# A change to a kernel

A Trainium2 kernel in raw Bass. Each change is traced through the code before it is run; then its result is given, and at the end why.

## The inputs

From the reference program:

~~~python
D_MODEL = 1024
BATCH = 1
SEQ = 1024
DEPTH = 1
ML_H = 4
ML_HD = D_MODEL // 8
ML_W = ML_H * ML_HD
ML_CONV = 4
ML_CHUNK = 64
ATT_H = 8
ATT_KV = 2
ATT_HD = 64
ATT_W = ATT_H * ATT_HD
WINDOW = 128
ATT_BLOCK = WINDOW
ROPE_THETA = 10000.0
MIX_W = ML_W + ATT_W
IN_COLS = 4 * ML_W + 2 * ML_H + ATT_W + 2 * ATT_KV * ATT_HD
D_FF = 2816
FFN_CONV = 3
N_MOD = 6
RMS_EPS = 1e-6
HEAD_DIM = 64
N_Q_HEADS = 8
N_KV_HEADS = 2
Q_PER_KV = N_Q_HEADS // N_KV_HEADS
ATTN_WIDTH = N_Q_HEADS * HEAD_DIM
KV_WIDTH = N_KV_HEADS * HEAD_DIM
ROPE_PAIRS = HEAD_DIM // 4
Q_BLOCK = 128
POOL_WINDOWS = (2, 4, 8, 16)
N_POOL_GROUPS = len(POOL_WINDOWS)
POOL_WIDTH = D_MODEL - ATTN_WIDTH
POOL_GROUP_DIM = POOL_WIDTH // N_POOL_GROUPS
MIX_WIDTH = ATTN_WIDTH + POOL_WIDTH
IN_WIDTH = ATTN_WIDTH + 2 * KV_WIDTH + POOL_WIDTH
D_FF_2 = ((8 * D_MODEL // 3 + 255) // 256) * 256
GRID_W = 64
EPS = 1e-6
_drawn_inputs = setup_inputs
def setup_inputs(seed=0):
    out = dict(first_inputs(seed))
    for name, value in second_inputs(seed + 1).items():
        if name != "x":
            out[name + "_2"] = value
    return out
def setup_inputs(seed=0):
    import zlib
    import numpy as np
    out = dict(_drawn_inputs(seed))
    spreads = {}
    factors = {'pre_mix_g': 3.751,
     'ml_conv_b': 8.0,
     'ml_i_b': 200.0,
     'ml_norm_g': 7.46,
     'attn_sinks': 8.0,
     'attn_norm_g': 4.042,
     'post_mix_g': 3.787,
     'pre_ffn_g': 2.773,
     'ffn_conv_b': 6.994,
     'post_ffn_g': 3.962,
     'norm1_g_2': 2.774,
     'q_norm_g_2': 8.0,
     'k_norm_g_2': 8.0,
     'pool_b_2': 6.442,
     'pool_scale_2': 3.127,
     'norm2_g_2': 7.709}
    for name, (base, spread) in spreads.items():
        noise = np.random.default_rng([zlib.crc32(name.encode()), seed]).standard_normal(out[name].shape)
        drawn = base * np.exp(spread * noise) if base else spread * noise
        out[name] = __import__('jax').numpy.asarray(drawn.astype(out[name].dtype))
    for name, factor in factors.items():
        out[name] = (out[name] * factor).astype(out[name].dtype)
    return out
~~~

## The kernel

This version passes the check below. Parts that the changes do not touch are left out, as marked.

~~~python
import math
from contextlib import ExitStack
import concourse.bass as bass
from concourse import mybir
F32 = mybir.dt.float32
F32R = mybir.dt.float32r
ALU = mybir.AluOpType
ACT = mybir.ActivationFunctionType
AX = mybir.AxisListType
P = 128
D = 1024
T = 1024
DK = D // P
NB = T // P
HALF = 512
FF = 2816
FT = FF // P
# ... lines 18 to 55 left out
    def half(self, mul=1, add=0):
        return At(self.off // 2, self.i, self.per // 2).val(mul, add)
# ... lines 58 to 69 left out
        self.eng, self.sem, self.n, self.box = eng, sem, start[0], start
# ... lines 71 to 74 left out
    def wait(self, back=0):
# ... lines 76 to 80 left out
def block_kernel(nc, a, out):
    ctx = ExitStack()
    with ctx:
# ... lines 84 to 86 left out
        def sem(name):
            if name not in sems:
                sems[name] = cleared.pop() if cleared else ctx.enter_context(nc.semaphore(name))
            return sems[name]
# ... lines 91 to 101 left out
        identF = sb("identF", [P, P])
# ... lines 103 to 146 left out
        ps = [ctx.enter_context(nc.psum_tensor(f"ps{i}", [P, T], F32)) for i in range(4)]
        up, down = ps[0:2], ps[2:4]
# ... lines 149 to 174 left out
        def split_hi_half(act, w, part, gate, n, done):
            cols_ = slice(part * HALF, (part + 1) * HALF)
# ... lines 177 to 183 left out
        def split_lo_half(dve, w, part, ready, n, done):
            cols_ = slice(part * HALF, (part + 1) * HALF)
# ... lines 186 to 238 left out
        def half(h):
            return slice(h * HALF, (h + 1) * HALF)
# ... lines 241 to 295 left out
        xt = ar(0, DK, T)
# ... lines 297 to 374 left out
            def pe(self, pe):
                if self.rounds == 2:
                    for k in range(DK):
                        pe.wait_ge(self.sq_done, k + 1)
                        sum_squares(self.sums[1], cbuf[:, k % 2, :], k == 0, k == DK - 1).then_inc(self.sum_done, 1)
# ... lines 380 to 418 left out
        with nc.Block("setup") as block:
# ... lines 420 to 472 left out
            def _(pe):
# ... lines 474 to 482 left out
                def turn(k):
                    if k >= 2:
                        pe.wait_ge(x_copied, k - 1)
                    for b in range(NB):
                        if k == 0 and b % 4 == 0:
                            pe.wait_ge(s_x[b // 4], 16)
                        mm = nc.tensor.transpose(down[k % 2][:, b * P:(b + 1) * P], xin[:, b, k * P:(k + 1) * P],
                                                 identF[:, :])
                    mm.then_inc(x_turned, 1)
# ... lines 492 to 734 left out
        LATE = len(late_row)
# ... lines 736 to 923 left out
        def in_dve(dve):
# ... lines 925 to 971 left out
            for t in range(N_IN):
# ... lines 973 to 997 left out
                for m in late_at(t):
# ... lines 999 to 1004 left out
                    add_ada_row(late_acc[seg % 2], late_row[m % LATE], k).then_inc(late_added, 1)
                for seg in late_closed(t - 2):
                    dve.wait_ge(late_reduced, seg + 1)
                    modulate(ADA_FIRST + seg, down[1][:, seg * DK:(seg + 1) * DK]).then_inc(late_done, 1)
# ... lines 1009 to 1015 left out
        def in_pool(pool):
# ... lines 1017 to 1022 left out
            def query(n):
                t = n + 2
                c, hi = cbuf[:, t % 4, :], query_hi_of[n % 2]
                pool.wait_ge(query_hi, n + 1)
                nc.gpsimd.tensor_tensor(c.bitcast(F32R), c, hi.bitcast(F32), ALU.subtract).then_inc(query_lo, 1)
# ... lines 1028 to 1076 left out
        c_turned, c_tokens, c_weights, c_values, c_gain = (
            sem("chunk_" + x) for x in ("turned", "tokens", "weights", "values", "gains"))
# ... lines 1079 to 1138 left out
        def chunk_act(act, keys):
            def tokens(c):
# ... lines 1141 to 1146 left out
                nc.scalar.activation(value_tok[c % 2][:, :, 0:P], ps_v, ACT.Copy).then_inc(c_tokens, 1)
# ... lines 1148 to 1171 left out
        def chunk_pe(pe, keys):
            def turn(c):
                if c:
                    pe.wait_ge(c_tokens, c)
                    pe.wait_ge(c_weights, c)
                for h in range(ML_H):
                    if c == 0:
                        pe.wait_ge(up_free, N_IN - 1 + h)
                    nc.tensor.transpose(ps_k[:, h, :], qk[:, 4 + h, tok(c)], identF[:, :])
                    nc.tensor.transpose(ps_v[:, h, :], vt[:, h, tok(c)], identF[:, :])
                    mm = nc.tensor.matmul(ps_s[:, h, :], qk[:, 4 + h, tok(c)], qk[:, h, tok(c)], start=True, stop=True)
                mm.then_inc(c_turned, 1)
# ... lines 1184 to 1312 left out
        def attention(name, full, stage, ka, va, mix=None, following=None):
# ... lines 1314 to 1345 left out
            class Keys:
                def act_key(self, act, g, r):
                    nc.scalar.activation(khh[64 * r:64 * r + 64, g, pad:kn], ka[64 * g:64 * g + 64, :],
                                         ACT.Copy).then_inc(S["keys"], 1)
# ... lines 1350 to 1352 left out
                def turned(self):
                    return down[0][:, :].rearrange("p (c g d) -> p c g d", g=2, d=64)
                def act_values(self, act):
                    act.wait_ge(S["vturned"], 1)
                    nc.scalar.activation(vall[:, pad // P:, :, 64:128], self.turned(), ACT.Copy).then_inc(S["vhi"], 1)
# ... lines 1358 to 1377 left out
                def pe(self, pe):
                    for c in range(NB):
                        mm = nc.tensor.transpose(down[0][:, c * P:(c + 1) * P], va[:, c * P:(c + 1) * P], identF[:, :])
                    mm.then_inc(S["vturned"], 1)
# ... lines 1382 to 1430 left out
            def side(gr):
# ... lines 1432 to 1434 left out
            with nc.Block(name) as block:
# ... lines 1436 to 1499 left out
                def _(act):
# ... lines 1501 to 1518 left out
                    def body(n, more):
                        for e in range(per_n):
# ... lines 1521 to 1529 left out
                            for h in range(2):
                                act.wait_ge(S["turned"], u.val(2, h + 1))
                                nc.scalar.activation(half_of(pths[(e // units) % 2], e, h), half_src(h),
                                                     ACT.Copy).then_inc(S["p_hi"], 1)
# ... lines 1534 to 1550 left out
                    def copy_out(gr):
                        act.wait_ge(S["pv"], gr.val(add=1))
                        ge(act, S["out"], gr)
                        nc.scalar.activation(otmp[0:64, :], ps_o[side(gr)][64:128, :], ACT.Copy).then_inc(S["out_copy"], 1)
# ... lines 1555 to 1560 left out
                def _(pe):
# ... lines 1562 to 1590 left out
                    def turn(n, e):
                        u, sl = unit(n, e), e % 2
                        pe.wait_ge(S["scaled"], u.val(add=1))
                        for h in range(2):
                            ge(pe, S["p_lo"], At(2 * u.off + h, u.i, 2 * u.per), -1)
                            for k in range(4):
                                src = prob[sl][:, (4 * h + k) * P:(4 * h + k + 1) * P] if full else \
                                    prob[sl][:, k * wk + h * P:k * wk + (h + 1) * P]
                                mm = nc.tensor.transpose(ps_t[:, (4 * h + k) * P:(4 * h + k + 1) * P], src,
                                                         identF[:, :])
                            mm.then_inc(S["turned"], 1)
                    def values(gr, g, last, keys=range(nkc)):
# ... lines 1603 to 1608 left out
                        for k in keys:
                            if full:
                                v = vall[:, k, g, :]
                                nc.tensor.matmul(o_, v, pths[g][:, k, :], start=(k == 0), stop=False,
                                                 skip_group_check=True)
# ... lines 1614 to 1636 left out
                    def body(n, more):
                        for e in range(per_n):
# ... lines 1639 to 1653 left out
                            if group_under(n, e) is not None:
                                if full:
                                    part = e % units
# ... lines 1657 to 1769 left out
            def pe(self, pe):
                in_pe(pe)
                self.last_turn = chunk_pe(pe, self.keys)
                pe.wait_ge(c_scaled, NB)
# ... lines 1774 to 1781 left out
        class Mix:
# ... lines 1783 to 1801 left out
            def pool_add(self, pool, pair, h=0):
                total = self.square_of(h, 2 * pair)
                pool.wait_ge(self.squared, 4 * h + 2 * pair + 2)
                nc.gpsimd.tensor_tensor(total, total, self.square_of(h, 2 * pair + 1), ALU.add).then_inc(self.added, 1)
# ... lines 1806 to 1808 left out
            def pe_sum(self, pe, h):
                for pair in range(2):
                    pe.wait_ge(self.added, 2 * h + pair + 1)
# ... lines 1812 to 1847 left out
            def act(self, act):
                def hi(h, j):
                    act.wait_ge(self.product, 4 * h + j - 3)
                    nc.scalar.activation(hhi[:, j, half(h)], qa[:, j - 4, half(h)], ACT.Copy).then_inc(self.op_hi, 1)
                nc.scalar.activation(hhi[:, 3, :], self.tile(3), ACT.Copy).then_inc(self.op_hi, 1)
# ... lines 1853 to 1886 left out
        class OutProjection:
# ... lines 1888 to 1892 left out
            def sp(self, sp):
                sp.wait_ge(self.lead.op_lo, self.lead.lows)
                sp.dma_start(xt, x_park).then_inc(self.back, 16)
                for t in range(4, DK + 4):
                    load(sp, At(self.base + t), tile_source(At(self.base + t)))
            def pe(self, pe):
                norm, base = self.norm, self.base
                self.lead.pe_pair(pe, base, self.u0)
                for t in (2, 3):
                    pe.wait_ge(up_free, self.u0 + t + 1)
                    product(pe, up[t % 2], At(base + t))
                for i in range(4):
                    if i < 2:
                        pe.wait_ge(up_free, self.u0 + 4 + i + 1)
                    pe.wait_ge(lo_done, base + 4 + i + 1 + RAW)
                    product_half(quad[i], base + 4 + i, 0).then_inc(self.first_half, 1)
                product_half(quad[0], base + 4, 1, range(0, 4))
                norm.pe_sums(pe, 0, 0)
                product_half(quad[0], base + 4, 1, range(4, DK)).then_inc(used, 1)
                for i in (1, 2):
                    product_half(quad[i], base + 4 + i, 1).then_inc(used, 1)
                product_half(quad[3], base + 7, 1, range(0, 5))
                if norm.rounds == 2:
                    norm.pe_sums(pe, 1, 0)
                product_half(quad[3], base + 7, 1, range(5, DK)).then_inc(used, 1)
# ... lines 1918 to 1995 left out
        def feed_forward(name, base, y, conv_gelu, lead, norm, tail=None, next_w=None, finish=None):
# ... lines 1997 to 2000 left out
            if tail:
                B = {x: sem(f"{name}_tail_{x}") for x in ("sum", "added", "early_hi", "early_lo")}
            else:
                B = {x: sem(f"{name}_tail_{x}") for x in ("sum", "added")}
# ... lines 2005 to 2018 left out
            def tail_add(dve, n):
                fo, tok = n % DK, half(n // DK)
                dve.wait_ge(B["sum"], n + 1)
                nc.vector.tensor_tensor(y[:, fo, tok], y[:, fo, tok], tail_bank(n), ALU.add).then_inc(B["added"], 1)
# ... lines 2023 to 2070 left out
            def pe_program(pe):
# ... lines 2072 to 2084 left out
                def last_products():
# ... lines 2086 to 2088 left out
                    for n in range(2 * DK):
# ... lines 2090 to 2092 left out
                        else:
                            pe.wait_ge(B["added"], n - 3)
# ... lines 2095 to 2101 left out
                        if n == DK + 1:
                            pe.wait_ge(up_free, u0 + 4 * groups)
                            pe.wait_ge(B["added"], DK)
                        if DK + 1 <= n < DK + 5:
                            finish.pe(pe, n - DK - 1)
                    pe.wait_ge(B["added"], 2 * DK)
                    for b in range(NB // 2, NB):
                        finish.pe(pe, b)
                def tail_products():
                    rows = tail_rows()
                    def part(n, r, ending):
# ... lines 2113 to 2121 left out
                    def bank_free(n):
# ... lines 2123 to 2126 left out
                        elif n < DK + 4:
                            pe.wait_ge(B["added"], n - 7)
                        else:
                            pe.wait_ge(B["added"], n - 3)
# ... lines 2131 to 2145 left out
                    for n in range(DK, 2 * DK):
# ... lines 2147 to 2152 left out
                        else:
                            part(n, 3, False).then_inc(used, 4)
# ... lines 2155 to 2181 left out
            def act_program(act):
# ... lines 2183 to 2202 left out
                def pair_hi(g, k):
                    p = pair_no(g, k // 2)
                    act.wait_ge(F["prod"], p.val(add=1))
                    nc.scalar.activation(hidhi[:, p.off % 4, :], cb(p, 1), ACT.Copy).then_inc(F["phi"], 1)
# ... lines 2207 to 2226 left out
                def tail_operands():
                    nc.scalar.preload_act_table_set(LN_EXP)
                    act.wait_ge(F["plo"], FT)
                    def squares(h, k):
                        act.wait_ge(B["added"], h * DK + k + 1)
# ... lines 2232 to 2266 left out
            def dve_program(dve):
# ... lines 2268 to 2301 left out
                def add_down(g, rows, fos=range(DK)):
                    for fo in fos:
                        if fo == DK - 1:
                            dve.wait_ge(used, rows[1].val(add=1 + RING))
# ... lines 2306 to 2320 left out
                def middle(g):
                    rows = [tile_no(g, 4), tile_no(g, 5)]
# ... lines 2323 to 2342 left out
                def tail_operands():
                    g, rows = At(groups - 1), tail_rows()
# ... lines 2345 to 2353 left out
                    def add(n):
                        if n == 2 * DK - 1:
                            dve.wait_ge(used, next_w + RING)
                            nc.vector.tensor_tensor(y[:, DK - 1, half(1)], y[:, DK - 1, half(1)], tail_bank(n), ALU.add)\
                              .then_inc(B["added"], 1)
# ... lines 2359 to 2414 left out
        norm1_2 = HalfNorm("norm1_2", xt, lambda k: par_col("norm1_g_2", k), None, 0, y=y_ff, y_gain=lambda k: coef_col(3, k),
                           x_in=x_back, x_back=x_back2,
# ... lines 2417 to 2500 left out
        tables, squared, summed, logs, roots, normed, turned, stepped, q_hi, q_lo, passed = (
# ... lines 2502 to 2506 left out
        class SecondInput:
# ... lines 2508 to 2539 left out
            def rotate(self, pe, n):
# ... lines 2541 to 2546 left out
                mm.then_inc(turned, 1)
            def pe(self, pe):
                ffn1.pe(pe)
                norm1_2.pe_quad(pe, T_IN2, ffn1.early)
                for t in range(4, N_IN2):
                    pe.wait_ge(up_free, in2_base + t + 1)
                    w, acc = At(t + T_IN2), up[t % 2]
                    if t < 6:
                        product(pe, acc, w)
                        if t == 4:
                            self.head_sums(pe, 0)
                        else:
                            self.rotate(pe, 0)
                    else:
                        n = t - 5
                        between = {2: lambda n=n: self.head_sums(pe, n), 6: lambda n=n: self.rotate(pe, n)}
                        if t == 9:
                            between[7] = lambda: self.keys.pe(pe)
                        product_by_tiles(pe, acc, w, between, passed if t == 9 else None)
                pe.wait_ge(up_free, in2_base + 8 + 3)
# ... lines 2567 to 2581 left out
            def query_hi(self, act, j):
# ... lines 2583 to 2586 left out
                nc.scalar.activation(self.hi_part(j).bitcast(F32R), self.row_of(5 + j), ACT.Copy).then_inc(q_hi, 1)
            def act(self, act):
                ffn1.act(act)
                act.wait_ge(norm1_2.parked, 32)
                for t in range(N_IN2):
# ... lines 2592 to 2607 left out
                    if t in POOLED2:
# ... lines 2609 to 2615 left out
                        nc.scalar.activation(pool_u[:, g, :], acc, ACT.Copy).then_inc(up_free, 1)
                        act.wait_ge(up_free, in2_base + t + 3)
                        act.sem_inc(pooling.given, 1)
                    else:
                        nc.scalar.activation(self.row_of(t), acc, ACT.Copy).then_inc(up_free, 1)
# ... lines 2621 to 2634 left out
            def head_norm(self, dve, n):
                row = self.row_of(ROPED2[n])
# ... lines 2637 to 2639 left out
            def rope(self, dve, n):
                row = self.row_of(ROPED2[n])
                if n == 0:
                    dve.wait_ge(tables, 32)
                dve.wait_ge(turned, n + 1)
                nc.vector.tensor_tensor(turned_sin2, turned_sin2, sin_t, ALU.mult).then_inc(stepped, 1)
                nc.vector.tensor_tensor(row, row, cos_t, ALU.mult).then_inc(stepped, 1)
                dve.wait_ge(stepped, 3 * n + 2)
                nc.vector.tensor_tensor(row, row, turned_sin2, ALU.add).then_inc(stepped, 1)
            def query_lo(self, dve, j):
                row = self.row_of(5 + j)
                dve.wait_ge(q_hi, j + 1)
                nc.vector.tensor_tensor(row.bitcast(F32R), row, self.hi_part(j), ALU.subtract).then_inc(q_lo, 1)
# ... lines 2653 to 2694 left out
        class Operands:
# ... lines 2696 to 2700 left out
            def hi(self, act, j):
# ... lines 2702 to 2705 left out
                nc.scalar.activation(hhi[:, j, :], self.tile(j), ACT.Copy).then_inc(self.op_hi, 1)
# ... lines 2707 to 2747 left out
        class SecondNorm(HalfNorm):
            def park(self, sp):
                for h in range(2):
# ... lines 2751 to 2755 left out
                    sp.dma_start(x_park[:, :, half(h)], xt[:, :, half(h)]).then_inc(self.parked, 16)
# ... lines 2757 to 2836 left out
        class SplitFeedForward:
            PAIRS = FT
            Q = FT // 2
# ... lines 2840 to 2844 left out
            UNITS = 7 * Q
            def __init__(self, name, base, y, lead, norm, gate_w, val_w, v0, down_w, finish):
                self.base, self.y, self.lead, self.norm, self.finish = base, y, lead, norm, finish
                self.gate_w, self.val_w, self.v0, self.down_w = gate_w, val_w, v0, down_w
                self.F = {x: sem(f"{name}_{x}") for x in (
                    "raw0", "raw1", "wsum", "whi", "wlo", "tsum", "thi", "tlo", "mm", "gate", "first", "copied", "summed", "hsum",
                    "stored", "dload", "dsum", "dstored", "unit0", "unit1", "unit2", "unit3", "hi", "lo", "mm2",
                    "taken", "added", "xadd", "x_in")}
                self.early = None
                over_hi, over_lo = (v[:, :].rearrange("p (k t) -> p k t", t=T) for v in (chunk_work, lead_work))
                self.th, self.tl, self.x_in = sum_hi, sum_lo, over_hi
# ... lines 2856 to 2859 left out
                self.even, self.odd = (v.rearrange("p (a c) -> p a c", a=2)
# ... lines 2861 to 2867 left out
            def wh(self, e):
                return whi[:, (self.base + e // 2) % RING, half(e % 2)]
            def wl(self, e):
                return wlo[:, (self.base + e // 2) % RING, half(e % 2)]
# ... lines 2872 to 2877 left out
            def bank(self, j, z):
                b = (up, down)[j % 2]
# ... lines 2880 to 2884 left out
            def copied(self, eng, n, what):
                eng.wait_ge(self.F["copied"], 4 * n + {"c1": 1, "c7": 2, "c11": 3, "g2": 4}[what])
# ... lines 2887 to 2890 left out
            def added(self, eng, i, n):
                eng.wait_ge(self.F["added"], 4 * (i - 1) + n + 1)
# ... lines 2893 to 2897 left out
                return range(at, at + 1 + extra.get(j, 0))
            def down_slot(self, u):
                return u % 7
            def m_slot(self, u):
                at, h = ((4, 1), (0, 1), (0, 0), (4, 0))[u % 8 // 2]
                k = at + 2 * (u % 2)
                return self.tl[:, k, half(h)], self.tl[:, k + 1, half(h)]
# ... lines 2905 to 2911 stand in the diff
                else:
                    eng.wait_ge(self.F["mm2"], self.multiplied2(u - 8))
            def w_free(self, eng, u):
                if u < 7:
                    eng.wait_ge(self.F["mm"], 7 * (self.PAIRS - 3) + u + 1)
                else:
                    eng.wait_ge(self.F["mm2"], self.multiplied2(u - 7))
            def ends_at(self, u):
                i, q = divmod(u - 7, self.Q)
                return i if q == self.Q - 1 else None
            def row(self, n, h):
                return self.y[:, n, half(h)]
            def out_bank(self, side, n):
                return side[n // 2][:, half(n % 2)]
            def load_pair(self, sp, j):
                s = self.F["raw" + str(j % 2)]
                for t, (w, v0) in enumerate(((self.gate_w, 0), (self.val_w, self.v0))):
                    dst = self.tile_of(j, t).rearrange("p (k c) -> p k c", k=DK)
                    sp.dma_start(dst, columns(w, At(j), v0)).then_inc(s, 16)
            def store_hidden(self, sp, q):
# ... lines 2932 to 2937 left out
                for i, v in ((0, he[:, 1, :]), (1, ho[:, 1, :]), (2, ho[:, 0, :])):
                    sp.dma_start(hid_blocks[i, q], v).then_inc(F["stored"], 16)
                sp.wait_ge(F["hsum"], 4 * q + 4)
                for i, v in ((3, self.tb[0]), (4, self.tb[1]), (5, self.tb[2]), (6, he[:, 0, :])):
                    sp.dma_start(hid_blocks[i, q], v).then_inc(F["stored"], 16)
            def load_down_rows(self, sp, s):
# ... lines 2944 to 2948 left out
                for r, dst in ((2 * q, self.even), (2 * q + 1, self.odd)):
                    src = self.down_w[0][r * P:(r + 1) * P, :].rearrange("p (a c) -> p a c", a=2)[:, :, c0:c0 + 256]
                    sp.dma_start(dst, src).then_inc(self.F["dload"], 16)
            def store_down_sums(self, sp, s):
                q, c0 = s // 2, 256 * (s % 2)
                sp.wait_ge(self.F["dsum"], 4 * s + 4)
                for i, v in ((0, self.even), (2, self.odd)):
                    dst = down_sums[i:i + 2, q, :, c0:c0 + 256].rearrange("a p c -> p a c")
                    sp.dma_start(dst, v).then_inc(self.F["dstored"], 16)
            def load_unit(self, sp, u):
                F, (i, q) = self.F, divmod(u, self.Q)
                kind, at, block = self.DOWN[i]
                if u >= 4:
                    sp.wait_ge(F["lo"], 2 * (u - 4) + 2)
# ... lines 2963 to 2969 left out
            def sp(self, sp):
# ... lines 2971 to 2990 left out
                sp.wait_ge(F["dstored"], 32 * 2 * self.Q)
                sp.wait_ge(F["stored"], 112 * (self.Q - 1))
                for u in range(self.UNITS):
                    if u == 7:
                        self.store_hidden(sp, self.Q - 1)
                    if u == self.Q - 1:
                        sp.wait_ge(F["stored"], 112 * self.Q)
                    self.load_unit(sp, u)
                    if u == self.Q - 1:
                        sp.wait_ge(F["mm"], 7 * (self.PAIRS - 2))
                        sp.dma_start(self.x_in, x_park).then_inc(F["x_in"], 16)
                self.finish.sp(sp)
            def pe_pair(self, pe, j):
                F, n = self.F, j - 2
                for e in range(7):
                    z = (0, 1, 2, 0, 1, 2, 3)[e]
                    pe.wait_ge(F["wlo"], 7 * n + e + 1)
                    if e == 0:
                        if n < 2:
                            pe.wait_ge(F["gate"], n + 1)
                        else:
                            self.copied(pe, n - 2, "c11")
                    elif e == 1 and n >= 2:
                        self.summed(pe, n - 2, "u4")
                    elif e == 2:
# ... lines 3016 to 3019 left out
                    elif e == 3:
                        self.copied(pe, n, "c1")
                    elif e == 4:
                        self.summed(pe, n, "u2")
                    elif e == 5:
                        self.copied(pe, n, "c7")
                    elif e == 6 and n >= 2:
                        self.summed(pe, n - 2, "c12")
                    o, hi, lo = self.bank(j, z), self.wh(e), self.wl(e)
                    fresh = e in (0, 1, 2, 6)
                    for k in range(4):
                        if n == 0 and e in self.T_OF:
                            pe.wait_ge(F["tlo"], self.T_SPLITS.index((self.T_OF[e], k)) + 1)
                        ws = slice(k * P, (k + 1) * P)
                        mhi, mlo = self.operand(e, k)
                        nc.tensor.matmul(o, hi[:, ws], mhi, start=fresh and k == 0, stop=False, skip_group_check=True)
                        nc.tensor.matmul(o, hi[:, ws], mlo, start=False, stop=False, skip_group_check=True)
                        mm = nc.tensor.matmul(o, lo[:, ws], mhi, start=False, stop=(k == 3), skip_group_check=True)
                    mm.then_inc(F["mm"], 1)
            def pe_unit(self, pe, u):
                F, (i, q) = self.F, divmod(u, self.Q)
                side = down if i in (1, 2, 4, 6) else up
                pe.wait_ge(F["lo"], 2 * u + 2)
# ... lines 3043 to 3050 stand in the diff
                        if i == 2:
# ... lines 3052 to 3070 stand in the diff
                        self.added(pe, 5, 3)
# ... lines 3072 to 3080 stand in the diff
                    multiplied(act, At(self.base + e // 2))
                else:
                    act.wait_ge(F["mm"], 7 * (n - 1) + e + 1)
                if e in self.SUM_AT:
                    act.wait_ge(F["wsum"], 4 * n + self.SUM_AT[e])
                else:
                    act.wait_ge(F["raw" + str(j % 2)], 32 * (n // 2 + 1))
                nc.scalar.activation(self.wh(e), self.weight(j, e), ACT.Copy).then_inc(F["whi"], 1)
            def act_sum(self, act, i, k):
                at, h = self.T_AT[i]
                act.wait_ge(self.F["tsum"], 4 * k + 4)
                nc.scalar.activation(self.th[:, at + k, half(h)], kept[:, at + k, half(h)], ACT.Copy).then_inc(self.F["thi"], 1)
# ... lines 3093 to 3096 left out
            def act_second_gate(self, act, j):
# ... lines 3098 to 3100 left out
                nc.scalar.activation(g, g, ACT.Silu).then_inc(F["copied"], 1)
            def act_unit(self, act, u):
# ... lines 3103 to 3105 left out
                nc.scalar.activation(self.wh(self.down_slot(u)), self.sums[s], ACT.Copy).then_inc(F["hi"], 1)
                self.m_free(act, u)
                nc.scalar.activation(self.m_slot(u)[0], shared[:, s * HALF:(s + 1) * HALF], ACT.Copy).then_inc(F["hi"], 1)
            def act_ended(self, act, i):
                if i != 1:
                    return
                for n in range(4):
                    act.wait_ge(self.F["mm2"], self.ended(1, n))
                    nc.scalar.activation(self.row(n, 0), self.out_bank(down, n), ACT.Copy).then_inc(self.F["taken"], 1)
            def act(self, act):
# ... lines 3116 to 3130 left out
                for j in range(2, self.PAIRS):
                    n = j - 2
                    def ahead(e):
                        if j < last:
                            self.act_weight(act, j + 1, e)
                        elif e:
# ... lines 3137 to 3145 left out
                    nc.scalar.activation(self.gate_of(j)[:, half(1)], self.bank(j, 0), ACT.Copy).then_inc(F["copied"], 1)
# ... lines 3147 to 3149 left out
                    nc.scalar.activation(self.val_of(j)[:, half(1)], self.bank(j, 2), ACT.Copy).then_inc(F["copied"], 1)
                    ahead(2)
                    act.wait_ge(F["mm"], 7 * n + 4)
                    nc.scalar.activation(self.gate_of(j)[:, half(0)], self.bank(j, 0), ACT.Silu).then_inc(F["copied"], 1)
# ... lines 3154 to 3156 left out
                for u in range(7, self.UNITS):
                    self.act_ended(act, self.ends_at(u))
                    self.act_unit(act, u)
                self.finish.act(act)
            def dve_weight(self, dve, j, e):
                F, n = self.F, j - 2
                dve.wait_ge(F["whi"], 7 * n + e + 1)
                nc.vector.tensor_tensor(self.wl(e), self.weight(j, e), self.wh(e).bitcast(F32), ALU.subtract).then_inc(F["wlo"], 1)
# ... lines 3165 to 3174 left out
            def dve_product(self, dve, j, h):
                F, n = self.F, j - 2
                if h == 0:
                    self.copied(dve, n, "c11")
                    self.summed(dve, n, "c21")
                    if j % 2 == 0:
                        dve.wait_ge(F["stored"], 112 * (j // 2))
                else:
                    self.copied(dve, n, "g2")
# ... lines 3184 to 3192 left out
            def dve_unit(self, dve, u):
                F, s = self.F, u % 4
                dve.wait_ge(F["hi"], 2 * u + 1)
                e = self.down_slot(u)
                nc.vector.tensor_tensor(self.wl(e), self.sums[s], self.wh(e).bitcast(F32), ALU.subtract).then_inc(F["lo"], 1)
                dve.wait_ge(F["hi"], 2 * u + 2)
                mhi, mlo = self.m_slot(u)
                nc.vector.tensor_tensor(mlo, shared[:, s * HALF:(s + 1) * HALF], mhi.bitcast(F32), ALU.subtract)\
                  .then_inc(F["lo"], 1)
            def dve_ended(self, dve, i):
                F = self.F
                if i is None or i == 0:
                    return
# ... lines 3206 to 3229 stand in the diff
                for i, k in self.T_SPLITS[0:12]:
                    self.dve_sum(dve, i, k)
                for e in range(4):
                    self.dve_weight(dve, 2, e)
                for i, k in self.T_SPLITS[12:]:
                    self.dve_sum(dve, i, k)
# ... lines 3236 to 3239 left out
                for j in range(2, self.PAIRS):
                    n = j - 2
                    g, v = self.gate_of(j), self.val_of(j)
                    def ahead(e):
                        if j < last:
                            self.dve_weight(dve, j + 1, e)
                        elif e:
# ... lines 3247 to 3252 left out
                    self.copied(dve, n, "c1")
# ... lines 3254 to 3262 left out
                    self.copied(dve, n, "c7")
# ... lines 3264 to 3266 left out
                    nc.vector.tensor_tensor(v[:, half(0)], v[:, half(0)], self.bank(j, 2), ALU.add).then_inc(F["summed"], 1)
                    self.dve_product(dve, j, 0)
                    ahead(5)
                    ahead(6)
                self.dve_last_block(dve, last)
                self.dve_product(dve, last, 1)
# ... lines 3273 to 3279 stand in the diff
                pool.wait_ge(self.F[name], n)
            def pool_weights(self, pool, j):
                F, n = self.F, j - 2
                pool.wait_ge(F["raw" + str(j % 2)], 32 * (n // 2 + 1))
                if n:
                    pool.wait_ge(F["wlo"], 7 * n)
# ... lines 3286 to 3300 left out
            def pool_hidden(self, pool, q):
# ... lines 3302 to 3304 left out
                else:
                    self.summed(pool, 2 * q - 1, "product1")
                    pool.wait_ge(F["stored"], 112 * q)
# ... lines 3308 to 3312 left out
            def pool_down(self, pool, s):
                F, e, o = self.F, self.even, self.odd
# ... lines 3315 to 3320 left out
            def pool(self, pool):
# ... lines 3322 to 3333 left out
                self.pool_hidden(pool, self.Q - 1)
                pool.wait_ge(F["x_in"], 16)
                for at, h, ready in ((4, 1, 1), (0, 0, 4), (4, 0, 4)):
                    for n in range(4):
                        self.added(pool, ready, n)
                        r = self.row(at + n, h)
                        nc.gpsimd.tensor_tensor(r, r, self.x_in[:, at + n, half(h)], ALU.add).then_inc(F["xadd"], 1)
        x_again = sem("x_again")
        norm2_2 = SecondNorm("norm2_2", xt, lambda k: par_col("norm2_g_2", k), None, 4, keep=kept)
        operands2 = Operands()
        out2 = OutSecond("w_out_2", T_OUT2, operands2, norm2_2, x_again)
        out2.first_added = sem("w_out_2_first_added")
# ... lines 3346 to 3378 stand in the diff
        "attn_sinks", "attn_norm_g", "w_out", "post_mix_g", "pre_ffn_g", "w_up", "ffn_conv_w", "ffn_conv_b",
        "w_down", "post_ffn_g", "norm1_g_2", "w_in_2", "q_norm_g_2", "k_norm_g_2", "pool_w_2", "pool_b_2",
        "pool_scale_2", "w_out_2", "norm2_g_2", "w_gate_2", "w_up_2", "w_down_2"]
def position_tables():
    import numpy as _np
    f = _np.float32
    t = _np.arange(T)
# ... lines 3386 to 3389 left out
    row = ((t // 64).astype(f)[None, :] * inv[:, None]).astype(f)
    col = ((t % 64).astype(f)[None, :] * inv[:, None]).astype(f)
    two = _np.tile(_np.concatenate([row, row, col, col]), (2, 1))
    rope = _np.stack([_np.cos(one), _np.sin(one), _np.cos(two), _np.sin(two)], axis=1).astype(f)
    edge = _np.zeros((4, 2, 8), f)
    for g, w in enumerate((2, 4, 8, 16)):
# ... lines 3396 to 3413 left out
~~~

## The check

Each version is built for the chip and then run in the instruction-level simulator with its race detector on. The run must end, and the outputs must be finite and agree with the reference within bounds. A version can fail by a data race, a semaphore race, a deadlock, NaN or inf, wrong values, a read of memory that it has not written, or a refusal by the build. The simulator fills memory that was never written with NaN and refuses most reads of bytes that still belong to an earlier tile.

## Change 1, to the kernel above

~~~diff
--- before.py
+++ after.py
@@ -2905,7 +2905,7 @@
             def multiplied2(self, u, n=3):
                 return u + 3 * (u // self.Q) + (n + 1 if u % self.Q == self.Q - 1 else 1)
             def ended(self, i, n):
-                return self.multiplied2(self.Q * i + self.Q - 1, n)
+                return self.multiplied2(self.Q * i + self.Q - 1, n) - (1 if i == 6 else 0)
             def m_free(self, eng, u):
                 if u < 8:
                     eng.wait_ge(self.F["mm"], 7 * (self.PAIRS - 3) + (2, 3, 5, 6)[u // 2])
@@ -3043,8 +3043,6 @@
                 if q == 0 and i < 2:
                     self.copied(pe, self.PAIRS - 4 + i, "c11")
                     self.summed(pe, self.PAIRS - 4 + i, "c12")
-                hi, lo = self.wh(self.down_slot(u)), self.wl(self.down_slot(u))
-                mhi, mlo = self.m_slot(u)
                 fresh = q == 0 and i in (0, 1, 4, 5)
                 for n in range(4):
                     if q == 0 and i >= 2:
@@ -3052,19 +3050,29 @@
                             pe.wait_ge(F["taken"], n + 1)
                         else:
                             self.added(pe, i - 2, n)
-                    ws, o = slice(n * P, (n + 1) * P), self.out_bank(side, n)
-                    nc.tensor.matmul(o, hi[:, ws], mhi, start=fresh, stop=False, skip_group_check=True)
-                    nc.tensor.matmul(o, hi[:, ws], mlo, start=False, stop=False, skip_group_check=True)
-                    mm = nc.tensor.matmul(o, lo[:, ws], mhi, start=False, stop=(q == self.Q - 1), skip_group_check=True)
+                    mm = self.unit_row(u, n, side, fresh)
                     if n == 3 or q == self.Q - 1:
                         mm.then_inc(F["mm2"], 1)
+            def unit_row(self, u, n, side, fresh=False):
+                hi, lo = self.wh(self.down_slot(u)), self.wl(self.down_slot(u))
+                mhi, mlo = self.m_slot(u)
+                ws, o = slice(n * P, (n + 1) * P), self.out_bank(side, n)
+                nc.tensor.matmul(o, hi[:, ws], mhi, start=fresh, stop=False, skip_group_check=True)
+                nc.tensor.matmul(o, hi[:, ws], mlo, start=False, stop=False, skip_group_check=True)
+                return nc.tensor.matmul(o, lo[:, ws], mhi, start=False, stop=(u % self.Q == self.Q - 1), skip_group_check=True)
+            def pe_last_units(self, pe):
+                F, a, b = self.F, self.UNITS - 2, self.UNITS - 1
+                pe.wait_ge(F["lo"], 2 * b + 2)
+                for n in range(4):
+                    self.unit_row(a, n, down)
+                    self.unit_row(b, n, down).then_inc(F["mm2"], 1)
             def pe(self, pe):
                 F = self.F
                 self.lead.pe(pe)
                 self.norm.pe_quad(pe, self.base)
                 for j in range(2, self.PAIRS):
                     self.pe_pair(pe, j)
-                for u in range(self.UNITS):
+                for u in range(self.UNITS - 2):
                     self.pe_unit(pe, u)
                     b = u - 6 * self.Q - 4
                     if b == 0:
@@ -3072,9 +3080,12 @@
                         pe.wait_ge(F["xadd"], 12)
                     if 0 <= b < NB // 2:
                         self.finish.pe(pe, b)
-                self.added(pe, 6, 3)
-                for b in range(NB // 2, NB):
-                    self.finish.pe(pe, b)
+                    elif b == NB // 2:
+                        self.finish.pe_left(pe)
+                self.pe_last_units(pe)
+                for n in range(4):
+                    self.added(pe, 6, n)
+                    self.finish.pe_right(pe, n)
             def act_weight(self, act, j, e):
                 F, n = self.F, j - 2
                 if n == 0:
@@ -3206,24 +3217,27 @@
                 if i == 2:
                     dve.wait_ge(F["x_in"], 16)
                 for n in range(4):
-                    dve.wait_ge(F["mm2"], self.ended(i, n))
-                    up_n, down_n = self.out_bank(up, n), self.out_bank(down, n)
-                    if i == 1:
-                        dve.wait_ge(F["taken"], n + 1)
-                        nc.vector.tensor_tensor(self.row(4 + n, 1), self.row(n, 0), up_n, ALU.add).then_inc(F["added"], 1)
-                    elif i == 2:
-                        nc.vector.tensor_tensor(self.row(n, 1), self.x_in[:, n, half(1)], down_n, ALU.add).then_inc(F["added"], 1)
-                    elif i == 3:
-                        nc.vector.tensor_tensor(self.row(n, 0), self.row(n, 0), up_n, ALU.add).then_inc(F["added"], 1)
-                    elif i == 4:
-                        self.added(dve, 3, n)
-                        nc.vector.tensor_tensor(self.row(4 + n, 0), self.row(n, 0), down_n, ALU.add).then_inc(F["added"], 1)
-                    elif i == 5:
-                        dve.wait_ge(F["xadd"], 4 + n + 1)
-                        nc.vector.tensor_tensor(self.row(n, 0), self.row(n, 0), up_n, ALU.add).then_inc(F["added"], 1)
-                    else:
-                        dve.wait_ge(F["xadd"], n + 1)
-                        nc.vector.tensor_tensor(self.row(4 + n, 1), self.row(4 + n, 1), down_n, ALU.add).then_inc(F["added"], 1)
+                    self.dve_ended_row(dve, i, n)
+            def dve_ended_row(self, dve, i, n):
+                F = self.F
+                dve.wait_ge(F["mm2"], self.ended(i, n))
+                up_n, down_n = self.out_bank(up, n), self.out_bank(down, n)
+                if i == 1:
+                    dve.wait_ge(F["taken"], n + 1)
+                    nc.vector.tensor_tensor(self.row(4 + n, 1), self.row(n, 0), up_n, ALU.add).then_inc(F["added"], 1)
+                elif i == 2:
+                    nc.vector.tensor_tensor(self.row(n, 1), self.x_in[:, n, half(1)], down_n, ALU.add).then_inc(F["added"], 1)
+                elif i == 3:
+                    nc.vector.tensor_tensor(self.row(n, 0), self.row(n, 0), up_n, ALU.add).then_inc(F["added"], 1)
+                elif i == 4:
+                    self.added(dve, 3, n)
+                    nc.vector.tensor_tensor(self.row(4 + n, 0), self.row(n, 0), down_n, ALU.add).then_inc(F["added"], 1)
+                elif i == 5:
+                    dve.wait_ge(F["xadd"], 4 + n + 1)
+                    nc.vector.tensor_tensor(self.row(n, 0), self.row(n, 0), up_n, ALU.add).then_inc(F["added"], 1)
+                else:
+                    dve.wait_ge(F["xadd"], n + 1)
+                    nc.vector.tensor_tensor(self.row(4 + n, 1), self.row(4 + n, 1), down_n, ALU.add).then_inc(F["added"], 1)
             def dve(self, dve):
                 F, last = self.F, self.PAIRS - 1
                 self.lead.dve(dve)
@@ -3273,7 +3287,8 @@
                 for u in range(7, self.UNITS):
                     self.dve_ended(dve, self.ends_at(u))
                     self.dve_unit(dve, u)
-                self.dve_ended(dve, 6)
+                for n in range(3):
+                    self.dve_ended_row(dve, 6, n)
                 self.finish.dve(dve)
             def pool_link(self, pool, name, n, ins):
                 ins.then_inc(self.F[name], 1)
@@ -3346,33 +3361,68 @@
         rows = chunk_work[:, :].rearrange("p (b d) -> p b d", d=D)
         out_v = out[0].rearrange("(b p) d -> b p d", p=P)
         class Output:
+            LATE = range(NB // 2, NB)
             def __init__(self):
                 self.turned, self.copied, self.stored = sem("out_turned"), sem("out_copied"), sem("out_stored")
-                self.other = sem("out_other_half")
+                self.left, self.right = sem("out_left_turned"), sem("out_right_turned")
+                self.left_copied, self.act_right, self.dve_right = sem("out_left_copied"), sem("out_act_right"), sem("out_dve_right")
+            def late_bank(self, b):
+                return up[b % 2][:, half(b // 2 % 2)]
+            def turn(self, o, k, b):
+                return nc.tensor.transpose(o, xt[:, k, b * P:(b + 1) * P], identF[:, :])
             def pe(self, pe, b):
                 if b >= 2:
                     pe.wait_ge(self.copied, b - 1)
-                if b >= NB // 2 + 2:
-                    pe.wait_ge(self.other, b - NB // 2 - 1)
                 for k in range(DK):
-                    mm = nc.tensor.transpose(up[b % 2][:, k * P:(k + 1) * P], xt[:, k, b * P:(b + 1) * P], identF[:, :])
+                    mm = self.turn(up[b % 2][:, k * P:(k + 1) * P], k, b)
                 mm.then_inc(self.turned, 1)
+            def pe_left(self, pe):
+                for b in self.LATE:
+                    pe.wait_ge(self.copied, 3 if b % 2 == 0 else 4)
+                    for k in range(4):
+                        mm = self.turn(self.late_bank(b)[:, k * P:(k + 1) * P], k, b)
+                    mm.then_inc(self.left, 1)
+            def pe_right(self, pe, n):
+                for i, b in enumerate(self.LATE):
+                    if n == 0:
+                        pe.wait_ge(self.left_copied, i + 1)
+                    mm = self.turn(self.late_bank(b)[:, n * P:(n + 1) * P], 4 + n, b)
+                    if n >= 2:
+                        mm.then_inc(self.right, 1)
             def act(self, act):
-                for b in range(NB):
-                    wide = slice(0, T) if b < NB // 2 else half(0)
+                for b in range(NB // 2):
                     act.wait_ge(self.turned, b + 1)
-                    nc.scalar.activation(rows[:, b, wide], up[b % 2][:, wide], ACT.Copy).then_inc(self.copied, 1)
+                    nc.scalar.activation(rows[:, b, :], up[b % 2][:, :], ACT.Copy).then_inc(self.copied, 1)
+                for i, b in enumerate(self.LATE):
+                    act.wait_ge(self.left, i + 1)
+                    nc.scalar.activation(rows[:, b, half(0)], self.late_bank(b), ACT.Copy).then_inc(self.left_copied, 1)
+                for part in range(2):
+                    for i, b in enumerate(self.LATE):
+                        if i % 2 == 0:
+                            act.wait_ge(self.right, 4 * part + i + 1)
+                            cols_ = slice(384, 512) if part else slice(0, 384)
+                            nc.scalar.activation(rows[:, b, half(1)][:, cols_], self.late_bank(b)[:, cols_], ACT.Copy)\
+                              .then_inc(self.act_right, 1)
             def dve(self, dve):
-                for b in range(NB // 2, NB):
-                    dve.wait_ge(self.turned, b + 1)
-                    nc.vector.tensor_copy(rows[:, b, half(1)], up[b % 2][:, half(1)]).then_inc(self.other, 1)
+                for part in range(2):
+                    if part:
+                        ffn2.dve_ended_row(dve, 6, 3)
+                    for i, b in enumerate(self.LATE):
+                        if i % 2:
+                            dve.wait_ge(self.right, 4 * part + i + 1)
+                            cols_ = slice(384, 512) if part else slice(0, 384)
+                            nc.vector.tensor_copy(rows[:, b, half(1)][:, cols_], self.late_bank(b)[:, cols_]).then_inc(self.dve_right, 1)
             def sp(self, sp):
-                for b in range(NB):
+                for b in range(NB // 2):
                     sp.wait_ge(self.copied, b + 1)
-                    if b >= NB // 2:
-                        sp.wait_ge(self.other, b - NB // 2 + 1)
                     sp.dma_start(out_v[b], rows[:, b, :]).then_inc(self.stored, 16)
-                sp.wait_ge(self.stored, 16 * NB)
+                for i, b in enumerate(self.LATE):
+                    sp.wait_ge(self.left_copied, i + 1)
+                    sp.dma_start(out_v[b][:, half(0)], rows[:, b, half(0)]).then_inc(self.stored, 16)
+                for i, b in enumerate(self.LATE):
+                    sp.wait_ge(self.dve_right if i % 2 else self.act_right, 2 + i // 2 + 1)
+                    sp.dma_start(out_v[b][:, half(1)], rows[:, b, half(1)]).then_inc(self.stored, 16)
+                sp.wait_ge(self.stored, 16 * (NB + NB // 2))
         ffn2 = SplitFeedForward("ffn2", T_FF2, xt, out2, norm2_2, a["w_gate_2"], a["w_up_2"], 0, a["w_down_2"], Output())
         attention("attn2", True, SecondInput, ka, va, mix=operands2, following=ffn2)
 _INS = ["x", "c", "w_ada", "b_ada", "pre_mix_g", "w_in", "ml_conv_w", "ml_conv_b", "ml_i_b", "ml_f_b", "ml_norm_g",
~~~

### Trace

1. The hunks.
- H1: `ended(6, n)` is lowered by 1; touches the `mm2` waits.
- H2: `pe_unit` is split into `unit_row`; `pe_last_units` interleaves units 75 and 76 into `down`; the unit loop ends at 74.
- H3: `pe_left` runs at `b == 4`; the tail waits `added(6, n)` and calls `pe_right(n)`.
- H4: `dve_ended_row` is factored out, same text.
- H5: `dve` adds rows 0 to 2 of group 6; row 3 moves to `Output.dve`.
- H6: `Output` gets five new semaphores and drops `other`; `late_bank` maps four blocks to the four banks of `up`; the copies and stores are split.

2. The `mm2` count. FT = 22, Q = 11, UNITS = 77. For u = 74, `multiplied2` gives 74 + 18 + 1 = 93. Before, unit 75 gave 94 and unit 76 gave 76 + 18 + n + 1 = 95 to 98. Now `pe_last_units` makes four increments, 94 to 97, and `ended(6, n)` = 94 + n. Increment 94 + n sits on the last matmul of row n of unit 76, after row n of unit 75. The Trainium skill, PSUM — Partial Sum Buffer, states that matmuls start and complete in program order, so the row is complete. Other users of `multiplied2`: `w_free` reaches u − 7 = 69 and `m_free` reaches u − 8 = 68, both below 74. The counts agree.

3. Operands of the last units. `pe.wait_ge(F["lo"], 2 * b + 2)` is 154, the last increment of `dve_unit(76)`. Weight slots are 75 % 7 = 5 and 76 % 7 = 6. `m_slot(75)` has at = 0, h = 1, k = 2; `m_slot(76)` has at = 0, h = 0, k = 0, so they are distinct. Does `lo` = 154 need anything after `pe_last_units`? `m_free(act, 76)` waits for unit 68 only. `self.finish.act` comes after all `act_unit` calls. No cycle. With q = 9 and 10 the `q == 0` waits did not apply, and `fresh` was false. Each row has its own bank `out_bank(down, n)`, and the DVE read of bank n overlaps only PE writes to later banks.

4. `pe_left` at u = 74 (74 − 66 − 4 = 4). Banks: b = 4 is `up[0]` half 0, b = 5 is `up[1]` half 0, b = 6 is `up[0]` half 1, b = 7 is `up[1]` half 1. Earlier readers: the ACT copy of block 2 (`copied` = 3) reads all of `up[0]`, block 3 (`copied` = 4) all of `up[1]`. The waits `3 if b % 2 == 0 else 4` match. ACT reaches those copies after `act_unit(76)`, which needs units 68 and 69 plus the loads of `load_unit(76)`, which waits for `lo` of unit 72. The end of `load_unit` and the head of `act_unit` are left out. From the printed lines PE may stall at u = 74 but is released.

5. Sources of `pe_left`: `xt[:, 0:4, half(1)]`, that is `row(n, 1)`. DVE writes them at i = 2 with `x_in` added, increments `added` 5 to 8. PE waits `self.added(pe, 5, 3)` = 20 at b = 0. No later group writes `row(n, 1)`, and the pool list (4,1), (0,0), (4,0) leaves it alone. Final and ordered.

6. `pe_right(n)`. Source `xt[:, 4 + n, half(1)]` is written by `dve_ended_row(6, n)`, increment 21 + n, and `added(pe, 6, n)` waits for 20 + n + 1. At n = 0 each bank is overwritten after `left_copied` ≥ i + 1. `right` counts 1 to 4 at n = 2 and 5 to 8 at n = 3. Readers wait for `4 * part + i + 1`: part 0 reads columns 0:384, written by n = 0, 1, 2 of that bank; part 1 reads 384:512. Both are covered.

7. Cycle check on DVE. Order: rows 0 to 2, part 0 copies (`right` 2 and 4, needing `added` 23), row 3 (`mm2` 97, already issued before `pe_right`), part 1 copies (`right` 6 and 8, needing `added` 24). Every wait is reachable.

8. Bank sharing between the part 0 copies and `pe_right(3)`. The transpose at n = 3 writes columns 384:512 of a bank whose columns 0:384 are read by part 0. What holds it back? Only `self.added(pe, 6, 3)` = 24, since `left_copied` is waited at `n == 0` only.
- DVE banks (i = 1, 3): the copies are issued on DVE before the add that gives `added` = 24. The increment comes from a later instruction of the same strict FIFO queue, and PE waits on it. This is at least a chain through one engine, and is not the weak place.
- ACT banks (i = 0, 2; `up[0]` half 0 and half 1): ACT waits `right` ≥ 1 and ≥ 3, copies, and increments `act_right`. The only waiter of `act_right` is `sp.wait_ge(self.dve_right if i % 2 else self.act_right, ...)`. PE never waits on it, and DVE never waits on it. So `added` = 24 says nothing about the ACT copies.

9. A schedule. PE ends `pe_right(2)`, `right` = 4. ACT starts the copy of `up[0]` half 0 at `right` = 1 and then that of `up[0]` half 1. DVE does two copies and one add, then PE transposes into `up[0]` half 0 and half 1. No semaphore orders either transpose after the ACT reads. In timing, ACT has two copies of 384 columns against three DVE operations, so ACT will often be done first, but nothing enforces it. The bytes are disjoint. The Trainium skill, PSUM — Partial Sum Buffer, states that two engines on one bank and quadrant collide even at different addresses, and that guarding is by bank. Each half of `up[i]` is 512 fp32, one bank, and both accesses span all 128 partitions. This is an unordered PE write against an ACT read of one bank.

10. Other engine pairs on a bank. ACT reads `up[0]` only in the right phase and DVE `up[1]` only. ACT's left reads of `up[1]` precede the DVE reads through `left_copied`, PE and `right`. During `pe_left` ACT reads bank b while PE writes bank b + 1 of the list, a different one.

11. Accumulation bits. Each transpose overwrites its own 128 columns, and no group is open in `up` after group 5 was added. Data in the other columns stays.

12. Stores. `act_right` counts 1, 2 for part 0 and 3, 4 for part 1; i = 0 waits 3 and i = 2 waits 4. `dve_right` likewise: i = 1 waits 3, i = 3 waits 4. Twelve DMAs give 192 = 16 × (8 + 4). Every half of `rows` is written before its store.

13. Overwrite of `rows`. `rows` and `x_in` both lie in `chunk_work`; `rows[:, b, half(h)]` is `x_in[:, b, half(h)]`. The left copies now come earlier and write `x_in[:, 4:8, half(0)]`, read by the pool adds 9 to 12. PE waits `xadd` ≥ 12 at b = 0, before `left`. The right copies follow the same wait.

14. Semaphores. Four more are taken through `sem`. The core has 256, of which some are reserved, and the total in use cannot be formed from the printed lines.

15. Weighing. Counts, data flow and progress close. One fault is on the printed lines: the n = 3 transposes into both banks of `up[0]` are unordered with the ACT part 0 copies from them. The lack of order holds on every schedule, while a true overlap in time is only possible, and the bytes differ, so a check by time or by bytes could let it through. The forecast is a PSUM bank conflict reported as a data race.

Verdict before the run: it fails with a data race (chance of passing: 36 in 100).

### Result

The version failed with a data race.

~~~text
PsumBankConflict: PSUM bank conflict (core 0): PE WRITE(ps0) and the earlier Activation READ(ps0) both use PSUM bank 0, partitions 0-31, and nothing orders them: the earlier instruction is Activation instruction #1370 and engine PE is only synchronized with Activation instructions through #1369.
Prior Instruction I-8664 : ACT Activation wait:S[mix_logs]>=1 out=[dt.float32@chunk_work_set+4608:[[8192, 128], [1, 384]]] in=[dt.float32@ps0_set:[[1024, 128], [1, 384]], 0, 1, 0] func=ActivationFunctionType.Copy  update:S[mix_squares_added]++1
Current Instruction I-15810 :  PE Matmult wait:S[attn_scaled]>=24 out=[dt.float32@ps0_set+384:[[1024, 128], [1, 128]]] in=[dt.float32@identF_set:[[128, 128], [1, 128]], dt.float32@arena_set+7680:[[18176, 128], [1, 128]]] start_tensor_calc=True stop_tensor_calc=True is_transpose=True tile_size=(128, 128) tile_position=(0, 0)  update:S[mix_logs]++1
~~~

## Trying a fix

Steps 8 and 9 found it: reader #1370 is the part 0 copy for b = 4 (`rows` offset 4608), the writer `pe_right(3)`'s transpose at ps0+384 (source 7680, k = 7). A PE wait on `act_right` must order both even blocks; b = 6 shares the slip.

~~~diff
--- before.py
+++ after.py
@@ -3387,4 +3387,6 @@
                     if n == 0:
                         pe.wait_ge(self.left_copied, i + 1)
+                    elif n == 3 and i % 2 == 0:
+                        pe.wait_ge(self.act_right, i // 2 + 1)
                     mm = self.turn(self.late_bank(b)[:, n * P:(n + 1) * P], 4 + n, b)
                     if n >= 2:
~~~

PE now waits for `act_right` 1 and 2 before the n = 3 transposes into the two banks of `up[0]`. Those copies need only `right` 1 and 3, issued at n = 2, so no cycle arises. Later increments 3 and 4 follow on ACT, so the counts stay ordered. The odd banks are held by `added` = 24 after the DVE copies. The remaining risk is a second fault that stopped behind the first, likely small. Chance of passing: 89 in 100.

The patched version passed the check.

The run confirms that ordering the n = 3 transposes after the ACT part 0 copies suffices in the simulator; the patched version was not run on a chip. The patch cures the fault and keeps the split of the change. The waits for b = 4 and b = 6 were not tested apart. A DVE wait for `act_right` to reach 2 before `ffn2.dve_ended_row(dve, 6, 3)` would be another place; that version was not run.

## Why change 1 failed

The deciding rule comes from the Trainium skill, PSUM — Partial Sum Buffer: two engines on one bank and quadrant need ordering even at disjoint columns. Before the change, `Output.pe` waited on `copied` and, for blocks 6 and 7, on `other` before it reused a bank, so both reading engines were covered.

On a chip an overlap in time would raise `PSUM_COLLISION` and could corrupt the read; whether it overlaps is not run.

The trace in hindsight. Steps 8 and 9 decided it. The doubt in step 15 is settled: the check reports an unordered pair on one bank although the bytes differ. The ordering of the DVE banks in step 8 is borne out as well: the patched version adds no wait for the odd blocks, and the check accepts the chain through `added` = 24. Step 4 rested on left-out lines of `load_unit` and `act_unit`, and step 14 on a semaphore total that could not be formed; the patched version keeps those waits and semaphores and passes, which clears both as far as the check goes.

To carry over. When a change fills one PSUM bank in parts and copies an early part out before the last part is written, check that each later PE write waits on a semaphore chain that includes the copy of every engine reading that bank, or goes to another bank or another quadrant. Disjoint columns of one bank and quadrant give no protection between any two of TensorE, ScalarE and VectorE, whether they read or write.
